# A change to a kernel

A Trainium2 kernel in raw Bass. Each change is traced through the code before it is run; then its result is given, and at the end why.

## The inputs

From the reference program:

~~~python
D_MODEL = 1024
BATCH = 1
SEQ = 512
DEPTH = 2
GRID_W = 64
D_MIX = D_MODEL
ATTN_WIDTH = D_MIX // 2
SSD_WIDTH = D_MIX - ATTN_WIDTH
HEAD_DIM = 64
N_Q_HEADS = ATTN_WIDTH // HEAD_DIM
N_KV_HEADS = 2
KV_WIDTH = N_KV_HEADS * HEAD_DIM
Q_BLOCK = 128
ROPE_THETA = 10000.0
ROPE_AXIS_DIM = HEAD_DIM // 2
SSD_HEAD_DIM = 64
SSD_HEADS = SSD_WIDTH // SSD_HEAD_DIM
SSD_GROUPS = 2
D_STATE = 128
D_CONV = 5
CONV_PAD = D_CONV // 2
CHUNK = 128
CONV_CH = SSD_WIDTH + 2 * SSD_GROUPS * D_STATE
DT_MIN = 0.001
DT_MAX = 0.1
D_IN_PROJ = ATTN_WIDTH + 2 * KV_WIDTH + SSD_WIDTH + CONV_CH + 2 * SSD_HEADS
D_FF = -(-8 * D_MODEL // (3 * 256)) * 256
EPS = 1e-6
DEPTH_2 = 1
HG_HEADS = 8
HG_HEAD_DIM = 128
HG_WIDTH = HG_HEADS * HG_HEAD_DIM
HG_CHUNK = 64
LRU_WIDTH = D_MODEL
LRU_HEADS = 8
LRU_HEAD_DIM = LRU_WIDTH // LRU_HEADS
LRU_CONV = 4
LRU_C = 8.0
CONV_WIDTH = D_MODEL
CONV_KERNEL = 31
N_BRANCH = 3
D_FF_2 = 2816
_first_inputs = second_inputs
_narrow_inputs = second_inputs
def setup_inputs(seed=0):
    out = dict(first_inputs(seed))
    for name, value in second_inputs(seed + 1).items():
        if name != "x":
            out[name + "_2"] = value
    return out
def setup_inputs(seed=0):
    import zlib
    import numpy as np
    out = dict(_drawn_inputs(seed))
    spreads = {}
    factors = {'q_norm_w': 8.0,
     'k_norm_w': 8.0,
     'cv_dw_b_2': 3.15,
     'cv_ln_g_2': 5.155,
     'cv_ln_b_2': 5.108}
    for name, (base, spread) in spreads.items():
        noise = np.random.default_rng([zlib.crc32(name.encode()), seed]).standard_normal(out[name].shape)
        drawn = base * np.exp(spread * noise) if base else spread * noise
        out[name] = __import__('jax').numpy.asarray(drawn.astype(out[name].dtype))
    for name, factor in factors.items():
        out[name] = (out[name] * factor).astype(out[name].dtype)
    return out
~~~

## The kernel

This version passes the check below. Parts that the changes do not touch are left out, as marked.

~~~python
import numpy as np
import concourse.bass as bass
from concourse import mybir
F32 = mybir.dt.float32
F32R = mybir.dt.float32r
U8 = mybir.dt.uint8
ALU = mybir.AluOpType
ACT = mybir.ActivationFunctionType
AX = mybir.AxisListType.X
P = 128
T = 512
D = 1024
DT = 8
FT = 22
NH = 8
CH = 4
RAW = 4
SPL = 4
LOOK = 3
SLOT = 1024
HALVES = (slice(0, T // 2), slice(T // 2, T))
LEVELS = (1, 2, 4, 8, 16, 32, 64)
LAST = len(LEVELS) + 2
TAPS = 31
MIX_PART = {"hf": 1024, "hq": 0, "hg": 3072, "ca": 6144, "cb": 7168}
# ... lines 26 to 31 stand in the diff
ADD_SCALE = (1.0, 1.0, 1.0, 1.0, 0.5, 1.0, 0.5)
AFTER_FFN = {2: 0, 5: 1, 6: 2, 8: 3}
# ... lines 34 to 40 stand in the diff
    **dict.fromkeys(["sq", "hsq", "rsq", "rosq", "csq"], "square"),
    **dict.fromkeys(["root", "hroot", "rroot", "roroot", "croot"], "rooted"),
    **dict.fromkeys(["hlo", "flo", "ylo", "yls"], "xlow"),
    **dict.fromkeys(["hhi", "fhi", "yhi", "yhs"], "xhigh"),
}
def plan():
    s = []
    def fm(name, i, c0, rows=((0, DT),)):
        for r0, nr in rows:
            s.append((name, i, r0, nr, c0, P))
    def tm(name, i, c0):
        for r0 in range(0, DT, 2):
# ... lines 53 to 61 stand in the diff
            fm("w_out", l, j * P)
        for j in range(FT):
            fm("w_gate", l, j * P)
            fm("w_up", l, j * P)
# ... lines 66 to 113 left out
SIGNALS = (
    "act_bsig act_bt act_ca act_cbsig act_chain act_conv0 act_cv0 act_cvout act_cvsilu act_dexp act_half act_spread "
# ... lines 116 to 136 stand in the diff
    "fk": (("act", 1.4),), "qsilu": (("act", 0.69),), "ca": (("act", 0.69),), "gsilu": (("act", 0.69),),
    "cbsig": (("act", 0.69),), "sof": (("act", 1.0),),
    "rosq": (("act", 0.6),), "roroot": (("act", 1.35),), "yhi": (("act", 0.62),), "cv0": (("act", 0.81),),
    "cvout": (("act", 0.62),), "lx": (("act", 0.69),), "gelu": (("act", 0.69),), "xb0": (("act", 0.82),),
    "gact": (("act", 2.0),), "bsig": (("act", 0.69),), "yhs": (("act", 0.62),), "mu": (("act", 0.61),),
# ... lines 142 to 148 stand in the diff
    "yz": (("act", 0.65), ("dve", 0.75)), "max": (("dve", 0.7),), "nrm": (("dve", 0.2),), "prs": (("act", 0.66),),
    "yv": (("act", 0.35), ("dve", 0.35)), "hv": (("dve", 0.75),),
# ... lines 151 to 171 left out
class Order:
    def __init__(self):
        self.slots = plan()
# ... lines 175 to 178 left out
        self.bank, self.after = {}, {}
        self.emptied, self.bank_end, self.held = {b: [] for b in range(8)}, [0.0] * 8, set()
        self.ring = {"main": (0, 1, 2, 3), "side": (4, 5, 6, 7)}
# ... lines 182 to 187 stand in the diff
    def add(self, *step):
        group = GROUP.get(step[0], step[0])
        self.count[group] = self.n[step] = self.count.get(group, 0) + 1
        self.steps.append(step)
        t = self.now
        if FUNCTIONS.get(step[0], self.functions) != self.functions:
            self.functions = FUNCTIONS[step[0]]
            self.engine_end["act"] += 1.28
        for engine, us in TIMES.get(step[0], ()):
            t = self.engine_end[engine] = max(t, self.engine_end[engine]) + us
            if engine == "pe":
                self.now = t
            t += HANDOVER
        self.end[step] = t
        return step
    def take(self, key, ring="main"):
        self.run(lambda: any(b not in self.held for b in self.ring[ring]))
        b = min((b for b in self.ring[ring] if b not in self.held), key=lambda b: self.bank_end[b])
        self.held.add(b)
        self.bank[key], self.after[key] = b, self.emptied[b]
    def free(self, key, *evictions):
        b = self.bank[key]
        self.held.discard(b)
        self.emptied[b] = list(evictions)
        self.bank_end[b] = max(self.end[step] for _, step in evictions)
    def load(self):
        if self.next_load < len(self.slots):
            self.add("load", self.next_load)
            self.next_load += 1
# ... lines 217 to 223 left out
        self.low[k] = self.add("low", k)
        self.load()
    def slot(self, name, i, r0, c0):
        k = self.next_slot
        self.next_slot += 1
        s = self.slots[k]
        assert s[:3] + (s[4],) == (name, i, r0, c0), (s, name, i, r0, c0)
        self.advance()
        self.run(lambda: k in self.low)
        return k
    def release(self):
        self.used += 1
        self.advance()
# ... lines 237 to 244 left out
    def beat(self):
        while any(c[0] <= self.now for c in self.chains):
            self.resume(min(self.chains, key=lambda c: c[0]))
            self.fill(self.now)
        self.fill(self.now)
# ... lines 250 to 263 left out
    def run(self, ready=None):
        while self.chains and not (ready and ready()):
            chain = min(self.chains, key=lambda c: c[0])
            if chain[0] > self.now:
                self.fill(chain[0])
                self.now = max(self.now, chain[0])
            self.resume(chain)
    def until(self, *steps):
        while any(self.end.get(s, self.now + 1) > self.now for s in steps):
            yield 0.1
# ... lines 274 to 276 left out
    def room(self, count=1, ring="side"):
        while sum(b not in self.held and self.bank_end[b] <= self.now for b in self.ring[ring]) < count:
            yield 0.1
    def product(self, p, rhs, name, i, c0, rows=((0, DT),)):
        self.rhs[p] = rhs
        self.take(p)
        for r0, nr in rows:
            k = self.slot(name, i, r0, c0)
            for r in range(nr):
                self.slot_of[p, r0 + r] = (k, r, nr)
                self.add("row", p, r0 + r)
                if r == nr - 1:
# ... lines 289 to 295 stand in the diff
            self.final[p] = self.slot(name, i, 0, c0)
        for r in range(DT):
            if r in needs:
                self.run(lambda: needs[r] in self.n)
            for p, _, _, _ in wanted:
                self.slot_of[p, r] = (self.final[p], r, DT)
                self.add("row", p, r)
# ... lines 303 to 312 stand in the diff
            k = self.slot(name, i, r0, c0)
# ... lines 314 to 324 stand in the diff
        for j in (r0, r0 + 1):
# ... lines 326 to 332 stand in the diff
    def new_x(self, m, j):
        x = self.x_now[j]
        if m != 8:
            self.x["uhi", m, j] = self.x["ulo", m, j] = x
# ... lines 337 to 349 left out
    def mean_square(self, m):
# ... lines 351 to 358 left out
        done = self.add("root", m)
# ... lines 360 to 399 left out
    def last_tile(self, f, down, i, j):
# ... lines 401 to 404 left out
        for r0, nr in ((0, 8), (8, 8), (16, 6)):
# ... lines 406 to 410 left out
        self.final[p] = k
        self.spawn(self.last_half(0))
        for r in range(FT):
            _, i, nr = self.slot_of[p, r]
            self.add("hrow", p, r, 1)
            if i == nr - 1:
                self.release()
            self.beat()
        self.spawn(self.last_half(1))
    def last_half(self, h):
# ... lines 421 to 426 stand in the diff
            self.add("hscale", h, j)
# ... lines 428 to 505 left out
    def conv(self, l, j):
# ... lines 507 to 511 left out
        done = self.add("conv", l, j)
# ... lines 513 to 517 left out
    def to_tokens(self, l):
# ... lines 519 to 528 left out
        for i in (2, 3):
# ... lines 530 to 532 left out
            self.free(("xT", l, i), ("act_xta", self.add("xta", l, i)))
        yield from self.until(("xsilu", l, 5))
        for h in range(2):
            yield from self.room()
# ... lines 537 to 554 stand in the diff
        yield from self.room()
        self.take(("cums", l), "side")
        yield self.add("cums", l)
# ... lines 558 to 561 left out
        for d in range(2):
            done = self.add("xd", l, 0, d)
        yield done
        for n in range(3):
            yield from self.room(2)
            for d in range(2):
                self.take(("st", l, n, d), "side")
                done = self.add("st", l, n, d)
# ... lines 570 to 573 left out
            for d in range(2):
                done = self.add("stadd", l, n, d)
# ... lines 576 to 578 left out
    def ssd_decay(self, l):
        yield from self.until(("rope", l, 4))
        self.add("limits", l)
        for d in range(2):
            for g in range(2):
                yield from self.room()
                self.take(("run", l, d, g), "side")
                run = self.add("run", l, d, g)
# ... lines 587 to 660 left out
    def block1(self, l):
        self.add("tables", l)
        self.spill(l)
        self.advance(SPL)
        if l == 1:
# ... lines 666 to 689 stand in the diff
                raw(2 + t, c * P)
# ... lines 691 to 698 left out
        for chain in (self.ssd_decay, self.ssd_scores, self.ssd_rows):
# ... lines 700 to 911 left out
    def block2(self):
# ... lines 913 to 948 left out
        taken = {"hf": first_gate, "hq": queries, "hg": last_gate, "ca": conv_value, "cb": self.conv_gate}
# ... lines 950 to 981 left out
        self.ffn(3, "ffn2_w_in_2", "ffn2_w_in_2", "ffn2_w_out_2", 0, 2816)
# ... lines 983 to 1016 stand in the diff
        self.block2()
        self.run()
        assert self.next_slot == len(self.slots)
        return self
def build(nc, xkeep, stream, xin, vecs, consts, masks, limits, rope, hbias, gates, out):
# ... lines 1022 to 1033 left out
    WR = sb("WR", 16, [RAW, SLOT])
    WHI = sb("WHI", 32, [SPL, SLOT], F32R)
    WLO = sb("WLO", 48, [SPL, SLOT], F32R)
# ... lines 1037 to 1046 left out
    RSC = sb("RSC", 72.5625, [CH])
# ... lines 1048 to 1051 left out
    HHI = sb("HHI", 84, [DT, T], F32R)
    HLO = sb("HLO", 100, [DT, T], F32R)
    YHI = sb("YHI", 116, [DT, T], F32R)
    YLO = sb("YLO", 132, [DT, T], F32R)
    FHI = sb("FHI", 116, [FT, T], F32R)
    FLO = sb("FLO", 160, [FT, T], F32R)
    RQ = sb("RQ", 0, [4, T])
# ... lines 1059 to 1061 left out
    Z = sb("Z", 156, [CH, T])
    XBC = sb("XBC", 164, [DT, T])
    Q = sb("Q", 180, [4, T])
    KD = sb("KD", 188, [2, T])
    V = sb("V", 192, [CH, P])
# ... lines 1067 to 1071 left out
    DTR = sb("DTR", 206.25, [CH, 16])
# ... lines 1073 to 1099 left out
    YL = sb("YL", 0, [DT, T])
    GHA = sb("GHA", 156, [4, T])
    GHB = sb("GHB", 196, [4, T])
    MLO = sb("MLO", 148, [DT, T], F32R)
    MHI = sb("MHI", 164, [DT, T], F32R)
    CVA = sb("CVA", 148, [2, T])
# ... lines 1106 to 1111 left out
    CU = sb("CU", 164, [DT, T])
    VH = sb("VH", 180, [CH, D])
    MG = sb("MG", 180, [DT, T])
# ... lines 1115 to 1125 left out
    PS = [nc.alloc_psum_tensor(f"PS{i}", [P, 512], F32) for i in range(8)]
    IDN, ONES, BONES, TRIF, TRIB, UP, LOW = (CON[:, i, :] for i in range(7))
# ... lines 1128 to 1134 stand in the diff
    s_gw = [nc.alloc_semaphore(f"s_gw{i}") for i in range(2)]
    s_w = [nc.alloc_semaphore(f"s_w{i}") for i in range(RAW)]
    PRS = (PR[:, 0, :], PR[:, 1, :], SGB[:, 1, :], RQ[:, 3, :], RQ[:, 0, :])
    NORM_COLUMN = (at["nmix", 0], at["nffn", 0], at["nmix", 1], at["nffn", 1], at["fnorm"], at["nf1"], at["nmix2"], at["nf2"], at["nfin"])
    offset = [0]
    for _, _, _, nr, _, ncol in o.slots:
# ... lines 1141 to 1148 left out
        else:
            q.wait_ge(S["act_rooted"], n["root", m])
# ... lines 1151 to 1157 stand in the diff
        hi, lo = WHI[:, k % SPL, 0:size], WLO[:, k % SPL, 0:size]
        return (x.rearrange("p (r c) -> p r c", r=o.slots[k][3]) for x in (hi, lo))
# ... lines 1160 to 1163 left out
    def first_and_last(j, h):
        at_ = j % 2 * T + h
# ... lines 1166 to 1173 left out
    class Waits:
        def __init__(self, engine):
            self.engine, self.passed = engine, {}
        def wait_ge(self, sem, value):
            if self.passed.get(id(sem), 0) < value:
                self.passed[id(sem)] = value
                self.engine.wait_ge(sem, value)
    def weights_split(q, k):
        q.wait_ge(S["dve_low"], n[o.low[k]])
    def emptied(q, key):
        for signal, step in o.after[key]:
            q.wait_ge(S[signal], n[step])
    def done(q, p):
        q.wait_ge(S["pe_slot"], o.final[p] + 1)
    def done_chunk(q, p, c):
# ... lines 1189 to 1195 stand in the diff
            q.wait_ge(s_x[j[0]], 16)
        elif kind == "back":
# ... lines 1198 to 1202 left out
    def tensor_engine(e):
        q = Waits(e)
        def transposes(key, sources, ident=IDN):
            out = PS[o.bank[key]]
            emptied(q, key)
            for i, src in enumerate(sources):
                t = e.transpose(out[:, i * P:(i + 1) * P], src, ident)
            return t
        q.wait_ge(S["dve_warm"], 1)
        for _ in range(3):
            e.matmul(PS[7][:, :], WARM[:, 0:P], WARM[:, :], start=True, stop=True)
        for step in o.steps:
            kind, *a = step
            if kind == "row":
                p, r = a
                k, i, nr = o.slot_of[p, r]
                out = PS[o.bank[p]][:, :]
                hi, lo = weights(k)
                first, final = r == 0, k == o.final[p] and i == nr - 1
# ... lines 1222 to 1226 left out
                if right == "H":
                    xhi, xlo = HHI[:, r, :], HLO[:, r, :]
                    q.wait_ge(S["dve_xlow"], n["hlo", of[0], r])
                elif right == "U":
                    xhi, xlo = HHI[:, r, :], HLO[:, r, :]
                    q.wait_ge(S["dve_ulo"], n["ulo", of[0], r])
                elif right == "split" and of[0] == 3:
                    xhi, xlo = MHI[:, r, :], MLO[:, r, :]
                    q.wait_ge(S["dve_xlow"], n["yls", 3, r])
                elif right == "F":
                    xhi, xlo = FHI[:, r, :], FLO[:, r, :]
                    q.wait_ge(S["dve_xlow"], n["flo", of[0], r])
                else:
                    xhi, xlo = YHI[:, r, :], YLO[:, r, :]
# ... lines 1241 to 1248 left out
                e.matmul(out, hi[:, i, :], xhi, start=first, stop=False)
                e.matmul(out, hi[:, i, :], xlo, start=False, stop=False)
# ... lines 1251 to 1258 stand in the diff
                hi, lo = weights(k)
                out = PS[o.bank[*p, c]][:, :]
                if r0 == 0:
# ... lines 1262 to 1276 stand in the diff
                q.wait_ge(S["dve_acc"], n["acc", m, DT - 2])
                for h in range(2):
                    emptied(q, ("sum", m, h))
                    e.matmul(PS[o.bank["sum", m, h]][:, HALVES[h]], ONES, ACC[:, HALVES[h]], start=True, stop=False)
            elif kind == "hrow":
                p, r, h = a
                k, i, nr = o.slot_of[p, r]
                out, part = PS[o.bank[*p, h]], HALVES[h]
                hi, lo = weights(k)
# ... lines 1286 to 1301 left out
            elif kind == "sum":
# ... lines 1303 to 1313 left out
                e.matmul(PS[o.bank["sum", m, 0]][:, :], ONES, ACC[:, :], start=True, stop=True).then_inc(S["pe_ones"], 1)
            elif kind == "rmm":
                l, t = a
# ... lines 1317 to 1326 stand in the diff
                transposes(step, [XBC[:, i, c * P:(c + 1) * P] for i, c in TOKEN_BLOCKS[b]]).then_inc(S["pe_turn"], 1)
            elif kind == "bT":
                l, h = a
                q.wait_ge(S["act_xsilu"], n["xsilu", l, 5])
                transposes(step, [XBC[:, 4 + i, (2 * h + c) * P:(2 * h + c + 1) * P] for c in range(2) for i in range(2)]
                           ).then_inc(S["pe_turn"], 1)
            elif kind == "cums":
                l, = a
                emptied(q, step)
                q.wait_ge(S["dve_da"], n["dta", l])
# ... lines 1337 to 1504 left out
    def scalar_engine(e):
# ... lines 1506 to 1511 left out
        def inverse_root(dst, src, count, eps, signal):
            settle(e.activation(dst, src, ACT.Ln, bias=eps, scale=1.0 / count))
            e.activation(dst, dst, ACT.Exp, scale=-0.5).then_inc(S[signal], 1)
        functions = LOG_EXP
        e.preload_act_table_set(LOG_EXP)
        q.wait_ge(s_head, 16)
        for step in o.steps:
            kind, *a = step
            if FUNCTIONS.get(kind, functions) != functions:
# ... lines 1521 to 1530 stand in the diff
                if k >= SPL:
                    q.wait_ge(S["pe_slot"], k - SPL + 1)
                e.copy(hi, raw).then_inc(S["act_high"], 1)
            elif kind == "uhi":
# ... lines 1535 to 1538 left out
                e.activation(HHI[:, j, :], X[:, j, :], ACT.Copy, scale=norm_weight(m, j)).then_inc(S["act_uhi"], 1)
# ... lines 1540 to 1575 left out
            elif kind == "hsq":
                h, = a
                q.wait_ge(S["dve_add"], n["hadd", h])
                q.wait_ge(S["dve_acc"], n["acc", 8, DT - 3])
                e.activation(SQ[:, (DT - 1) % 2, HALVES[h]], X[:, DT - 1, HALVES[h]], ACT.Square).then_inc(S["act_square"], 1)
            elif kind == "hroot":
# ... lines 1582 to 1584 left out
                inverse_root(HF[:, 1, HALVES[h]], PS[o.bank["sum", 8, h]][:, HALVES[h]], D, vec("eps"), "act_rooted")
# ... lines 1586 to 1597 stand in the diff
                q.wait_ge(S["dve_gs"], n["gs", f, j])
                e.activation(SQ[:, j % 2, :], SQ[:, j % 2, :], ACT.Silu).then_inc(S["act_silu"], 1)
            elif kind == "fhi":
                f, j = a
                q.wait_ge(S["dve_mul"], n["mul", f, j])
                e.copy(FHI[:, j, :], HF[:, j % 2, :]).then_inc(S["act_xhigh"], 1)
            elif kind == "zsilu":
# ... lines 1605 to 1613 stand in the diff
                e.activation(XBC[:, j, :], PS[o.bank["xbc", l, j]][:, :], ACT.Copy, scale=col(l, "cw", 16 + j)).then_inc(S["act_conv0"], 1)
            elif kind == "xsilu":
                l, j = a
                q.wait_ge(S["dve_conv"], n["conv", l, j])
                e.activation(XBC[:, j, :], XBC[:, j, :], ACT.Silu, bias=col(l, "cb", j)).then_inc(S["act_xsilu"], 1)
# ... lines 1619 to 1637 stand in the diff
                q.wait_ge(S["act_raw"], n["raw", l, 2 + t])
                q.wait_ge(S["dve_xlow"], n["hlo", 2 * l, DT - 1])
                if t > 0:
                    q.wait_ge(S["pe_ones"], n["rmm", l, t - 1])
                e.activation(SGB[:, 0, :], RQ[:, (2 + t) % 4, :], ACT.Square).then_inc(S["act_square"], 1)
            elif kind == "rroot":
                l, t = a
                if t > 0:
                    q.wait_ge(S["dve_rope"], n["rope", l, t - 1])
                q.wait_ge(S["pe_ones"], n["rmm", l, t])
# ... lines 1648 to 1873 left out
            elif kind == "yhs":
                x, j = a
                if x == 1:
                    src = YL[:, j, :]
                    q.wait_ge(S["dve_yl"], n["yl", j])
                    done(q, ("br", 0, 7))
                elif x == 2:
                    src = CU[:, j, :]
                    done(q, ("br", 1, 7))
                    q.wait_ge(S["act_cvsilu"], n["cvsilu", j])
                else:
                    src = MG[:, j, :]
# ... lines 1886 to 1900 left out
            elif kind == "cvsilu":
                j, = a
                q.wait_ge(S["dve_cscale"], n["cscale", j])
                e.activation(CU[:, j, :], CU[:, j, :], ACT.Silu, bias=vec("cvn", j), scale=vec("cvg", j)).then_inc(S["act_cvsilu"], 1)
    def vector_engine(e):
        q = Waits(e)
        e.memset(WARM[:, :], 0.0).then_inc(S["dve_warm"], 1)
# ... lines 1908 to 1911 left out
            q.wait_ge(S["dve_own"], own[0])
# ... lines 1913 to 1922 stand in the diff
                e.tensor_tensor(lo, raw, hi.bitcast(F32), ALU.subtract).then_inc(S["dve_low"], 1)
# ... lines 1924 to 1926 left out
            elif kind == "ulo":
                m, j = a
                q.wait_ge(S["act_uhi"], n["uhi", m, j])
# ... lines 1930 to 1946 left out
                e.tensor_tensor(RS[:, :], RS[:, :], PS[o.bank["sum", 5, 1]][:, :], ALU.mult).then_inc(S["dve_root5"], 1)
# ... lines 1948 to 1999 left out
            elif kind == "hadd":
                h, = a
                part, p = HALVES[h], ("out", ADD_FFN[-1], DT - 1)
# ... lines 2003 to 2012 left out
            elif kind == "hscale":
                h, j = a
                part = HALVES[h]
# ... lines 2016 to 2026 left out
            elif kind == "conv":
                l, j = a
                q.wait_ge(S["act_conv0"], n["conv0", l, j])
                acc, src = XBC[:, j, :], PS[o.bank["xbc", l, j]]
                for k, s in ((0, -2), (1, -1), (3, 1), (4, 2)):
                    lo, hi = max(0, -s), T - max(0, s)
# ... lines 2033 to 2035 left out
                        settle(t)
# ... lines 2037 to 2046 stand in the diff
                l, t = a
                q.wait_ge(s_rope, 32 * (l + 1))
                q.wait_ge(S["act_raw"], n["raw", l, 2 + t])
                q.wait_ge(s_turn[t % 2], 64 * ((3 - t % 2) * l + t // 2 + 1))
                if t > 0:
                    q.wait_ge(S["dve_rope"], n["rope", l, t - 1])
# ... lines 2053 to 2065 left out
                e.tensor_copy(XST[:, 0, :], PS[o.bank["xT", l, b]][:, :]).then_inc(S["dve_xtd"], 1)
# ... lines 2067 to 2083 left out
                e.tensor_tensor(sd[6], sd[4], SD[:, 5, 0, :].unsqueeze(1).to_broadcast([P, CH, 16]), ALU.mult).then_inc(S["dve_da"], 1)
# ... lines 2085 to 2163 left out
                e.tensor_tensor(YA[:, :], YA[:, :], Z[:, c, :], ALU.mult).then_inc(S["dve_gyb"], 1)
# ... lines 2165 to 2175 left out
                e.scalar_tensor_tensor(YLO[:, 4 + i, :], PS[o.bank["zT", l, i]][:, :], col(l, "sn", i), YHI[:, 4 + i, :].bitcast(F32),
                                       ALU.mult, ALU.subtract).then_inc(S["dve_yz"], 1)
# ... lines 2178 to 2230 left out
                e.tensor_tensor(CU[:, j, :], CU[:, j, :], SGA[:, j % 2, :], ALU.mult).then_inc(S["dve_cu"], 1)
# ... lines 2232 to 2252 left out
                    e.tensor_tensor(qk, qk, totals(j, 1), ALU.mult).then_inc(S["dve_up"], 1)
# ... lines 2254 to 2260 left out
                    e.tensor_tensor(x, x, over, ALU.mult).then_inc(S["dve_up"], 1)
# ... lines 2262 to 2265 left out
                    e.tensor_scalar(kk[:, 0:P], kk[:, 0:P], total[:, 1:2], None, ALU.mult).then_inc(S["dve_up"], 1)
# ... lines 2267 to 2309 left out
                e.tensor_scalar(GT[:, :], GT[:, :], -2.0 * TINY, None, ALU.min).then_inc(S["dve_gt"], 1)
                e.tensor_tensor(GI[:, :], GI[:, :], XBS[j % 2][:, :], ALU.mult).then_inc(S["dve_gi"], 1)
# ... lines 2312 to 2314 left out
                e.tensor_tensor(GM[:, :], GM[:, :], GT[:, :], ALU.subtract).then_inc(S["dve_gd"], 1)
# ... lines 2316 to 2367 left out
    def gpsimd_engine(e):
        q = Waits(e)
        for step in o.steps:
# ... lines 2371 to 2399 left out
            elif kind == "rf":
                j, = a
                if j < 2:
                    done(q, ("hf", j))
                    e.memset(SAD[:, j, :, :], 0.0)
                    e.memset(SAC[:, j, :, :], 0.0).then_inc(S["pool_sac"], 1)
    def sync_engine(e):
        q = Waits(e)
        e.dma_start(VEC[:, 0:DT], vecs[:, 0:DT]).then_inc(s_head, 16)
        for step in o.steps:
            kind, *a = step
            if kind == "xin":
                j, = a
                e.dma_start(X[:, j, :], xin[:, j, :]).then_inc(s_x[j], 16)
# ... lines 2414 to 2430 stand in the diff
                    q.wait_ge(S["pe_slot"], o.final["out", 1, 7] + 1)
                e.dma_start(COS[:, :], rope[:, 0:T]).then_inc(s_rope, 16)
                e.dma_start(SIN[:, :], rope[:, T:2 * T]).then_inc(s_rope, 16)
            elif kind == "swap":
                l, t = a
                q.wait_ge(S["act_raw"], n["raw", l, 2 + t])
                if t > 1:
                    q.wait_ge(S["dve_rope"], n["rope", l, t - 2])
                for i in range(0, P, 64):
                    e.dma_start(ROT[i:i + 32, t % 2, :], RQ[i + 32:i + 64, (2 + t) % 4, :]).then_inc(s_turn[t % 2], 16)
# ... lines 2441 to 2470 left out
def shape_constants():
# ... lines 2472 to 2485 left out
    row = (np.arange(T) // 64).astype(np.float32)
# ... lines 2487 to 2491 left out
    rope = np.concatenate([np.cos(ang), sign * np.sin(ang)], 1).astype(np.float32)
    return consts.astype(np.float32), masks, limits, rope
def kernel(**inputs):
# ... lines 2495 to 2497 left out
    a = {k: np.asarray(v) for k, v in inputs.items()}
    pieces = []
# ... lines 2500 to 2506 stand in the diff
    stream = np.concatenate(pieces)
    at, nvec = columns()
    vecs = np.zeros((P, nvec), np.float32)
# ... lines 2510 to 2536 left out
    xin = np.ascontiguousarray(a["x"][0].T.reshape(DT, P, T).transpose(1, 0, 2))
    hbias = np.ascontiguousarray(np.broadcast_to(a["b_in_mix_2"][0, 2048:3072][None, :], (P, D)))
    gates = np.ascontiguousarray(a["lru_gate_w_2"][0].transpose(1, 2, 0, 3).reshape(8, P, 256))
    consts, masks, limits, rope = shape_constants()
    nc = _bacc.Bacc("TRN2", target_bir_lowering=False, num_devices=1)
    arrays, args = {}, []
    for name, v in (("stream", stream), ("xin", xin), ("vecs", vecs), ("consts", consts), ("masks", masks), ("limits", limits),
                    ("rope", rope), ("hbias", hbias), ("gates", gates)):
        arrays[f"in_{name}"] = v
        args.append(nc.dram_tensor(f"in_{name}", v.shape, _mybir.dt.from_np(v.dtype), kind="ExternalInput").ap())
# ... lines 2547 to 2552 left out
~~~

## The check

Each version is built for the chip and then run in the instruction-level simulator with its race detector on. The run must end, and the outputs must be finite and agree with the reference within bounds. A version can fail by a data race, a semaphore race, a deadlock, NaN or inf, wrong values, a read of memory that it has not written, or a refusal by the build. The simulator fills memory that was never written with NaN and refuses most reads of bytes that still belong to an earlier tile. The race detector takes semaphore waits and drains, with what follows from them, as order. Queue order serves between TensorE's matmuls and transposes, except in the row-tile case below; on another engine it does not order a compute instruction's write after an earlier compute instruction's read, whatever the distance. It also counts as data races, when nothing orders them, two engines on one PSUM bank and 32-partition quadrant, reads included; two matmuls from different row tiles of one tiling mode into one bank and quadrant; and two Pool instructions in which different Q7 cores both read or both write the same 16 partitions, the cores being counted from each operand's start partition. A wait on an engine's compute instruction covers its earlier compute instructions. Most reads of SBUF or PSUM bytes last written under another tensor's name are refused, padding included.

## Change 1, to the kernel above

~~~diff
--- before.py
+++ after.py
@@ -26,6 +26,9 @@
 MIX_ORDER = [(what, j + i) for j in range(0, 6, 2) for group in (("hf",), ("hq",), ("hg",), ("ca", "cb")) for i in range(2) for what in group]
 MIX_ORDER += [(what, j) for group in (("hf", "hq", "hg"), ("ca", "cb")) for j in (6, 7) for what in group]
 IN_ORDER = (4, 0, 10, 11, 12, 13, 14, 15, 1, 2, 3, 16, 17)
+TOKEN_COLUMNS = np.concatenate([np.arange(768, 1280), np.arange(640, 768), np.arange(2304, 2320)])
+WIDE = 400
+RESCALED = ({(5, 3): 0, (6, 1): 2, (6, 3): 4, (7, 3): 6}, {(3, 3): 0, (5, 1): 2, (6, 3): 4, (7, 3): 6})
 TINY = 2.0 ** -63
 NORM_FFN = (1, 3, 5, 7)
 ADD_FFN = (1, 3, 4, 6)
@@ -34,7 +37,7 @@
 AFTER_NORM = {1: 2, 3: 5, 5: 6, 7: 8}
 TOKEN_NORM = (0, 2, 6)
 GROUP = {
-    **dict.fromkeys(["dtT", "vT", "xT", "bT", "zT", "pT"], "turn"),
+    **dict.fromkeys(["xT", "bT", "zT", "pT"], "turn"),
     **dict.fromkeys(["add", "hadd"], "add"),
     **dict.fromkeys(["xscale", "hscale"], "xscale"),
     **dict.fromkeys(["sum", "hsum", "rmm", "romm", "cmm", "mean"], "ones"),
@@ -53,9 +56,8 @@
             s.append((name, i, r0, 2, c0, 512))
     down = ((0, 8), (8, 8), (16, 6))
     for l in range(2):
-        tm("w_in", l, 768)
-        fm("w_in", l, 2192)
-        fm("w_in", l, 640)
+        for r in range(DT):
+            s.append(("w_in", l, r, 1, 640, len(TOKEN_COLUMNS)))
         for c in IN_ORDER:
             fm("w_in", l, c * P)
         for j in range(DT):
@@ -116,21 +118,21 @@
     "act_ex act_exp act_fk act_ga act_gact act_gelu act_gln act_gm act_gsilu act_gsq act_high act_lx "
     "act_mu act_prs act_own act_pt act_qsilu act_raw act_root5 act_rooted act_silu act_sof act_square act_tanh act_v act_xb0 "
     "act_xhigh act_uhi act_xsilu act_xta act_yv act_yz act_zsilu dve_acc dve_add dve_cen dve_chain dve_conv dve_cscale "
-    "dve_cu dve_da dve_dt dve_gd dve_gi dve_goff dve_gs dve_gt dve_gyb dve_hv dve_low dve_low0 act_high0 dve_mask "
+    "dve_cu dve_da dve_dt dve_gd dve_gi dve_goff dve_gs dve_gt dve_gyb dve_hv dve_low dve_mask "
     "dve_macc dve_cacc dve_max dve_merge dve_mul dve_nrm dve_own dve_pick dve_runb pe_run dve_rf dve_rf0 "
     "dve_rcs dve_root5 dve_rope dve_ry dve_scale dve_stadd dve_tap dve_ulo dve_w dve_w45 dve_xbt dve_xc dve_xd dve_xlow dve_xscale "
     "dve_xtd pool_ya dve_yl dve_yv dve_yz dve_zout pe_cums pe_dec pe_gates pe_lp pe_off pe_ones pe_pv pe_qk "
-    "pe_ro pe_sc pe_half pe_slot pe_st pe_token pe_turn pe_yb pe_yt act_ytc pool_sac pe_far pe_near dve_up dve_tots dve_warm pe_urow "
+    "pe_ro pe_sc pe_half pe_slot pe_st pe_token pe_turn pe_yb pe_yt act_ytc pool_sac pe_far pe_near dve_up dve_tots dve_warm "
 ).split()
 TIMES = {
-    "row": (("pe", 0.68),), "trow": (("pe", 1.36),), "sum": (("pe", 0.9),), "sumx": (("pe", 0.86),),
-    "rmm": (("pe", 0.86),), "swap": (("sp", 1.8),), "kdup": (("sp", 3.0),), "xT": (("pe", 0.45),), "bT": (("pe", 0.45),), "dtT": (("pe", 0.45),),
-    "vT": (("pe", 0.45),), "zT": (("pe", 0.45),), "cums": (("pe", 0.6),), "st": (("pe", 0.87),), "sc": (("pe", 0.45),),
+    "row": (("pe", 0.68),), "zrow": (("pe", 0.9),), "trow": (("pe", 1.36),), "sum": (("pe", 0.9),), "sumx": (("pe", 0.86),),
+    "rmm": (("pe", 0.86),), "swap": (("sp", 1.8),), "kdup": (("sp", 3.0),), "xT": (("pe", 0.45),), "bT": (("pe", 0.45),),
+    "zT": (("pe", 0.45),), "cums": (("pe", 0.6),), "st": (("pe", 0.87),), "sc": (("pe", 0.45),),
     "run": (("pe", 0.9),), "runa": (("dve", 0.75),), "runb": (("dve", 0.75),), "dec": (("pe", 1.0),), "off": (("pe", 0.87),), "yt": (("pe", 1.75),), "ytc": (("act", 0.6),), "yb": (("pe", 0.45),), "qk": (("pe", 1.2),), "pT": (("pe", 0.45),),
     "pv": (("pe", 0.95),), "lp": (("pe", 0.65),), "near": (("pe", 0.45),), "far": (("pe", 0.9),), "ro": (("pe", 2.1),), "romm": (("pe", 0.86),),
     "gates": (("pe", 1.72),), "mean": (("pe", 0.86),), "cmm": (("pe", 0.86),), "macc": (("dve", 0.7),), "cacc": (("dve", 0.7),),
     "high": (("act", 1.04),), "uhi": (("act", 0.71),), "hhi": (("act", 0.62),), "sq": (("act", 0.61),), "root": (("act", 1.4),),
-    "silu": (("act", 0.6),), "fhi": (("act", 0.62),), "zsilu": (("act", 0.65),), "conv0": (("act", 0.69),),
+    "silu": (("act", 0.6),), "fhi": (("act", 0.62),), "zsilu": (("act", 0.95),), "conv0": (("act", 0.69),),
     "xsilu": (("act", 0.69),), "raw": (("act", 0.61),), "v": (("act", 1.0),), "rsq": (("act", 0.6),),
     "rroot": (("act", 1.35),), "xta": (("act", 0.75),), "bt": (("act", 0.61),), "ex": (("act", 0.7),),
     "dexp": (("act", 0.65),), "gsq": (("act", 1.2),), "exp": (("act", 0.75),), "pta": (("act", 0.6),),
@@ -142,7 +144,7 @@
     "csq": (("act", 0.62),), "croot": (("act", 1.35),), "cvsilu": (("act", 0.81),),
     "low": (("dve", 1.23),), "ulo": (("dve", 0.75),), "scale": (("dve", 0.75),), "hlo": (("dve", 0.7),), "acc": (("dve", 0.7),),
     "gs": (("dve", 0.7),), "mul": (("dve", 0.7),), "flo": (("dve", 0.7),), "add": (("dve", 1.5),), "xscale": (("dve", 0.75),),
-    "conv": (("dve", 3.2),), "dt": (("dve", 0.5),), "rcs": (("dve", 1.5),), "rope": (("dve", 1.4),), "xtd": (("dve", 0.7),),
+    "conv": (("dve", 3.2),), "dt": (("dve", 0.9),), "rcs": (("dve", 1.5),), "rope": (("dve", 1.4),), "xtd": (("dve", 0.7),),
     "dta": (("dve", 0.3), ("act", 0.5), ("dve", 0.2), ("act", 0.3), ("dve", 1.0)), "dte": (("dve", 0.4),),
     "xd": (("dve", 0.7),), "stadd": (("dve", 1.0),), "mask": (("dve", 0.7),), "xc": (("dve", 1.4),),
     "w": (("dve", 0.7),), "ya": (("pool", 1.1),), "goff": (("dve", 1.5),), "gyb": (("dve", 1.5),), "zout": (("dve", 0.7),),
@@ -182,6 +184,7 @@
         self.next_load = self.next_split = self.next_slot = 0
         self.used = 0
         self.slot_of, self.final, self.low, self.rhs, self.token = {}, {}, {}, {}, {}
+        self.tokens = 0
         self.x = {}
         self.x_now = [("xload", j) for j in range(DT)]
         self.chains, self.filler, self.pace = [], [], 0.1
@@ -289,7 +292,7 @@
                     self.release()
                 self.beat()
         self.final[p] = k
-    def product_group(self, rhs, wanted, needs={}, rescaled=None):
+    def product_group(self, rhs, wanted, needs={}):
         for p, name, i, c0 in wanted:
             self.rhs[p] = rhs
             self.take(p)
@@ -303,10 +306,8 @@
                 if r == DT - 1:
                     self.release()
                 self.beat()
-            if rescaled is not None and r % 2:
-                self.rescale(rescaled, p, r - 1)
     def product_tokens(self, p, rhs, name, i, c0, rescaled=None):
-        self.rhs[p], self.token[p] = rhs, len(self.token)
+        self.rhs[p] = rhs
         for c in range(CH):
             self.take((*p, c))
         for r0 in range(0, DT, 2):
@@ -314,11 +315,32 @@
             self.slot_of[p, r0] = k
             for c in range(CH):
                 self.add("trow", p, r0, c)
-                if c == CH - 1:
-                    self.release()
+                self.chunk(p, c)
                 self.beat()
                 if rescaled and (r0 // 2, c) in rescaled:
                     self.rescale(rhs[1], p, rescaled[r0 // 2, c])
+        self.final[p] = k
+    def chunk(self, p, c):
+        if c == CH - 1:
+            self.release()
+        else:
+            self.tokens += 1
+            self.token[p, c] = self.tokens
+    def product_wide(self, p, rhs, name, i, c0, rescaled):
+        self.rhs[p] = rhs
+        for c in range(CH):
+            self.take((*p, c))
+        for b in range(CH // 2):
+            self.take((*p, "rest", b), "side")
+        for r in range(DT):
+            k = self.slot(name, i, r, c0)
+            self.slot_of[p, r] = k
+            for c in range(CH):
+                self.add("zrow", p, r, c)
+                self.chunk(p, c)
+                self.beat()
+                if (r, c) in rescaled:
+                    self.rescale(rhs[1], p, rescaled[r, c])
         self.final[p] = k
     def rescale(self, m, p, r0):
         self.run(lambda: ("root", m) in self.n)
@@ -326,7 +348,7 @@
             self.x["scale", m, j] = self.x_now[j]
             self.add("scale", m, j)
         for j in (r0, r0 + 1):
-            self.after["hhi", m, j] = (p, r0)
+            self.after["hhi", m, j] = (p, j if (p, j) in self.slot_of else r0)
             self.add("hhi", m, j)
         for j in (r0, r0 + 1):
             self.add("hlo", m, j)
@@ -421,6 +443,8 @@
         self.add("hadd", h)
         yield self.add("hsq", h)
         yield from self.added(("sumx", 8))
+        if h == 0:
+            yield 2.5
         yield self.add("hsum", h)
         self.add("hroot", h)
         for j in range(DT):
@@ -537,18 +561,6 @@
             self.take(("bT", l, h), "side")
             yield self.add("bT", l, h)
             self.free(("bT", l, h), ("act_bt", self.add("bt", l, h)))
-    def dt_tokens(self, l):
-        yield from self.until(("raw", l, 0))
-        yield from self.room()
-        self.take(("dtT", l), "side")
-        yield self.add("dtT", l)
-        self.free(("dtT", l), ("dve_dt", self.add("dt", l)))
-    def v_tokens(self, l):
-        yield from self.until(("raw", l, 1))
-        yield from self.room()
-        self.take(("vT", l), "side")
-        yield self.add("vT", l)
-        self.free(("vT", l), ("act_v", self.add("v", l)))
     def ssd_states(self, l):
         yield from self.until(("dt", l))
         yield self.add("dta", l)
@@ -666,24 +678,25 @@
             self.add("w45")
         self.pace = 4.0
         self.spawn(self.mean_square(2 * l))
-        self.product_tokens(("z", l), ("U", 2 * l), "w_in", l, 768)
+        z = ("z", l)
+        self.product_wide(z, ("U", 2 * l), "w_in", l, 640, RESCALED[l])
         self.add("qns", l)
+        dt = self.add("dt", l)
         for c in range(CH):
-            self.free(("z", l, c), ("act_zsilu", self.add("zsilu", l, c)))
+            self.free((*z, c), ("act_zsilu", self.add("zsilu", l, c)))
+        v = self.add("v", l)
+        for b in range(CH // 2):
+            self.free((*z, "rest", b), ("act_zsilu", ("zsilu", l, 2 * b + 1)), ("act_v", v), ("dve_dt", dt))
         def raw(t, c0):
             self.product(("raw", l, t), ("H", 2 * l), "w_in", l, c0)
             taken(t)
         def taken(t):
-            first = {4: ("dtT", l), 5: ("vT", l), 6: ("kdup", l)}.get(t)
-            if first:
-                self.run(lambda: first in self.n)
+            if t == 6:
+                self.run(lambda: ("kdup", l) in self.n)
             self.free(("raw", l, t), ("act_raw", self.add("raw", l, t)))
         self.ring.update(main=(4, 5, 6), side=(0, 1, 2, 3, 7))
-        for chain in (self.dt_tokens, self.v_tokens, self.to_tokens, self.ssd_states, self.attention):
+        for chain in (self.to_tokens, self.ssd_states, self.attention):
             self.spawn(chain(l))
-        self.product_group(("U", 2 * l), [(("raw", l, 0), "w_in", l, 2192), (("raw", l, 1), "w_in", l, 640)], rescaled=2 * l)
-        taken(0)
-        taken(1)
         t = 0
         for c in IN_ORDER:
             if c < 10:
@@ -983,34 +996,25 @@
     def whole(self):
         for i in range(DT):
             self.x["uhi", 0, i] = self.x["ulo", 0, i] = self.x["sq", 0, i] = self.x_now[i]
-        self.add("xin", 0)
-        self.add("load0")
-        self.add("xin", 1)
-        self.load()
-        for j in range(2, DT, 2):
+        for j in range(DT):
             self.add("xin", j)
             self.load()
-            self.add("xin", j + 1)
         self.add("constants")
-        for j in range(0, DT, 2):
+        for j in range(DT):
             self.add("uhi", 0, j)
-            if j == 0:
-                self.add("high0")
-                self.add("ulo", 0, j)
-                self.add("low0")
-            self.add("high", j // 2)
-            self.add("uhi", 0, j + 1)
-            self.low[j // 2] = self.add("low", j // 2)
-            for i in (j, j + 1):
-                if i > 0:
-                    self.add("ulo", 0, i)
-            for kind, i in (("sq", j - 2), ("sq", j - 1), ("acc", j - 2), ("acc", j - 1)):
-                if i > 0 or i == 0 and kind == "sq":
-                    self.add(kind, 0, i)
-        for kind, i in (("sq", DT - 2), ("sq", DT - 1), ("acc", DT - 2), ("acc", DT - 1)):
-            self.add(kind, 0, i)
-        self.next_split = SPL
-        for _ in range(RAW):
+            if j < SPL + 2:
+                self.add("high", j)
+            self.add("ulo", 0, j)
+            if j < SPL + 2:
+                self.low[j] = self.add("low", j)
+            if j > 0:
+                self.add("sq", 0, j - 1)
+            if j > 1:
+                self.add("acc", 0, j - 1)
+        self.add("sq", 0, DT - 1)
+        self.add("acc", 0, DT - 1)
+        self.next_split = SPL + 2
+        for _ in range(2):
             self.load()
         for l in range(2):
             self.block1(l)
@@ -1128,7 +1132,7 @@
     def vec(name, i=0, n=1):
         return VEC[:, at[name] + i:at[name] + i + n]
     S = {name: nc.alloc_semaphore(name) for name in SIGNALS}
-    s_head, s_con, s_rope, s_hb, s_out, s_spill, s_lim, s_part, s_keys = (nc.alloc_semaphore(x) for x in ("s_head", "s_con", "s_rope", "s_hb", "s_out", "s_spill", "s_lim", "s_part", "s_keys"))
+    s_head, s_con, s_rope, s_hb, s_out, s_spill, s_lim, s_keys = (nc.alloc_semaphore(x) for x in ("s_head", "s_con", "s_rope", "s_hb", "s_out", "s_spill", "s_lim", "s_keys"))
     s_turn = [nc.alloc_semaphore(f"s_turn{i}") for i in range(2)]
     s_x = [nc.alloc_semaphore(f"s_x{i}") for i in range(DT)]
     s_back = [nc.alloc_semaphore(f"s_back{i}") for i in range(DT)]
@@ -1151,7 +1155,7 @@
     def col(l, name, i=0, count=1):
         return VEC[:, at[name, l] + i:at[name, l] + i + count]
     def slot_tiles(k):
-        part = slice(0 if k else 512, o.slots[k][3] * o.slots[k][5])
+        part = slice(0, o.slots[k][3] * o.slots[k][5])
         return WR[:, k % RAW, part], WHI[:, k % SPL, part], WLO[:, k % SPL, part]
     def weights(k):
         size = o.slots[k][3] * o.slots[k][5]
@@ -1189,7 +1193,7 @@
         if c == CH - 1:
             q.wait_ge(S["pe_slot"], o.final[p] + 1)
         else:
-            q.wait_ge(S["pe_token"], (CH - 1) * (DT // 2 * o.token[p] + DT // 2 - 1) + c + 1)
+            q.wait_ge(S["pe_token"], o.token[p, c])
     def x_ready(q, made):
         kind, i, *j = made if made[0] != "xload" else (made[0], 0, made[1])
         if kind == "xload":
@@ -1251,8 +1255,6 @@
                 t = e.matmul(out, lo[:, i, :], xhi, start=False, stop=final)
                 if i == nr - 1:
                     t.then_inc(S["pe_slot"], 1)
-                elif p[0] == "raw" and p[2] == 1 and r % 2:
-                    t.then_inc(S["pe_urow"], 1)
             elif kind == "trow":
                 p, r0, c = a
                 k = o.slot_of[p, r0]
@@ -1262,15 +1264,35 @@
                     emptied(q, (*p, c))
                 for i in range(2):
                     r = r0 + i
-                    if c == 0 and k == 0 and i == 0:
-                        q.wait_ge(S["dve_low0"], 1)
-                    elif c == 0:
+                    if c == 0:
                         weights_split(q, k)
                     q.wait_ge(S["dve_ulo"], n["ulo", o.rhs[p][1], r])
                     xhi, xlo = HHI[:, r, c * P:(c + 1) * P], HLO[:, r, c * P:(c + 1) * P]
                     e.matmul(out, xhi, hi[:, i, :], start=r == 0, stop=False)
                     e.matmul(out, xhi, lo[:, i, :], start=False, stop=False)
                     t = e.matmul(out, xlo, hi[:, i, :], start=False, stop=r == DT - 1)
+                t.then_inc(S["pe_slot" if c == CH - 1 else "pe_token"], 1)
+            elif kind == "zrow":
+                p, r, c = a
+                k = o.slot_of[p, r]
+                hi, lo = (w[:, 0, :] for w in weights(k))
+                out, rest = PS[o.bank[*p, c]][:, 0:WIDE], PS[o.bank[*p, "rest", c // 2]]
+                rest = rest[:, 256 * (c % 2):256 * (c % 2) + 256]
+                if r == 0:
+                    emptied(q, (*p, c))
+                    if c % 2 == 0:
+                        emptied(q, (*p, "rest", c // 2))
+                if c == 0:
+                    weights_split(q, k)
+                q.wait_ge(S["dve_ulo"], n["ulo", o.rhs[p][1], r])
+                xhi, xlo = HHI[:, r, c * P:(c + 1) * P], HLO[:, r, c * P:(c + 1) * P]
+                kw = {"skip_group_check": True}
+                e.matmul(out, xhi, hi[:, 0:WIDE], start=r == 0, stop=False)
+                e.matmul(rest, xhi, hi[:, WIDE:], start=r == 0 and c % 2 == 0, stop=False, **kw)
+                e.matmul(out, xhi, lo[:, 0:WIDE], start=False, stop=False)
+                e.matmul(rest, xhi, lo[:, WIDE:], start=False, stop=False, **kw)
+                e.matmul(out, xlo, hi[:, 0:WIDE], start=False, stop=r == DT - 1)
+                t = e.matmul(rest, xlo, hi[:, WIDE:], start=False, stop=r == DT - 1 and c % 2 == 1, **kw)
                 t.then_inc(S["pe_slot" if c == CH - 1 else "pe_token"], 1)
             elif kind == "sumx":
                 m, = a
@@ -1317,10 +1339,6 @@
                 emptied(q, step)
                 q.wait_ge(S["act_square"], n["rsq", l, t])
                 e.matmul(PS[o.bank[step]][:, :], BONES, SGB[:, 0, :], start=True, stop=True).then_inc(S["pe_ones"], 1)
-            elif kind == "dtT" or kind == "vT":
-                l, t = a[0], 0 if kind == "dtT" else 1
-                q.wait_ge(S["act_raw"], n["raw", l, t])
-                transposes(step, [RQ[:, t, c * P:(c + 1) * P] for c in range(CH)]).then_inc(S["pe_turn"], 1)
             elif kind == "xT":
                 l, b = a
                 q.wait_ge(S["act_xsilu"], n["xsilu", l, 3])
@@ -1521,10 +1539,7 @@
                 functions = FUNCTIONS[kind]
                 if functions == LOG_EXP:
                     e.preload_act_table_set(LOG_EXP)
-            if kind == "high0":
-                q.wait_ge(s_part, 16)
-                e.copy(WHI[:, 0, 0:512], WR[:, 0, 0:512]).then_inc(S["act_high0"], 1)
-            elif kind == "high":
+            if kind == "high":
                 k, = a
                 raw, hi, lo = slot_tiles(k)
                 q.wait_ge(s_w[k % RAW], 16 * (k // RAW + 1))
@@ -1586,12 +1601,7 @@
             elif kind == "hhi":
                 m, j = a
                 q.wait_ge(S["dve_scale"], n["scale", m, j])
-                if m == 6:
-                    q.wait_ge(S["pe_slot"], o.slot_of[o.after[step]] + 1)
-                elif j < DT - 2:
-                    q.wait_ge(S["pe_urow"], 3 * (m // 2) + j // 2 + 1)
-                else:
-                    q.wait_ge(S["pe_slot"], o.final["raw", m // 2, 1] + 1)
+                q.wait_ge(S["pe_slot"], o.slot_of[o.after[step]] + 1)
                 e.copy(HHI[:, j, :], HF[:, j % 2, :]).then_inc(S["act_xhigh"], 1)
             elif kind == "silu":
                 f, j = a
@@ -1605,9 +1615,11 @@
                 l, c = a
                 if c == 0:
                     q.wait_ge(s_spill, 16 * (l + 1))
-                done_chunk(q, ("z", l), c)
+                done_chunk(q, ("z", l), c | 1)
                 q.wait_ge(S["act_rooted"], n["root", 2 * l])
-                e.activation(Z[:, c, :], PS[o.bank["z", l, c]][:, :], ACT.Silu, scale=RSC[:, c:c + 1]).then_inc(S["act_zsilu"], 1)
+                rest = PS[o.bank["z", l, "rest", c // 2]][:, 256 * (c % 2):256 * (c % 2) + T - WIDE]
+                e.activation(Z[:, c, 0:WIDE], PS[o.bank["z", l, c]][:, 0:WIDE], ACT.Silu, scale=RSC[:, c:c + 1])
+                e.activation(Z[:, c, WIDE:T], rest, ACT.Silu, scale=RSC[:, c:c + 1]).then_inc(S["act_zsilu"], 1)
             elif kind == "conv0":
                 l, j = a
                 done(q, ("xbc", l, j))
@@ -1619,19 +1631,16 @@
             elif kind == "raw":
                 l, t = a
                 done(q, ("raw", l, t))
-                if t == 4:
-                    q.wait_ge(S["pe_turn"], n["dtT", l])
-                elif t == 5:
-                    q.wait_ge(S["pe_turn"], n["vT", l])
-                elif t == 6:
+                if t == 6:
                     q.wait_ge(s_keys, 64 * (l + 1))
                 e.copy(RQ[:, t % 4, :], PS[o.bank["raw", l, t]][:, :]).then_inc(S["act_raw"], 1)
             elif kind == "v":
                 l, = a
-                q.wait_ge(S["pe_turn"], n["vT", l])
+                done(q, ("z", l))
                 q.wait_ge(S["act_rooted"], n["root", 2 * l])
                 for c in range(CH):
-                    t = e.activation(V[:, c, :], PS[o.bank["vT", l]][:, c * P:(c + 1) * P], ACT.Copy, scale=RSC[:, c:c + 1])
+                    at_ = 256 * (c % 2) + T - WIDE
+                    t = e.activation(V[:, c, :], PS[o.bank["z", l, "rest", c // 2]][:, at_:at_ + P], ACT.Copy, scale=RSC[:, c:c + 1])
                 t.then_inc(S["act_v"], 1)
             elif kind == "rsq":
                 l, t = a
@@ -1913,10 +1922,7 @@
         q.wait_ge(s_head, 16)
         for step in o.steps:
             kind, *a = step
-            if kind == "low0":
-                q.wait_ge(S["act_high0"], 1)
-                e.tensor_tensor(WLO[:, 0, 0:512], WR[:, 0, 0:512], WHI[:, 0, 0:512].bitcast(F32), ALU.subtract).then_inc(S["dve_low0"], 1)
-            elif kind == "low":
+            if kind == "low":
                 k, = a
                 raw, hi, lo = slot_tiles(k)
                 q.wait_ge(S["act_high"], n["high", k])
@@ -2037,10 +2043,11 @@
                 t.then_inc(S["dve_conv"], 1)
             elif kind == "dt":
                 l, = a
-                q.wait_ge(S["pe_turn"], n["dtT", l])
+                done(q, ("z", l))
                 q.wait_ge(S["act_rooted"], n["root", 2 * l])
                 for c in range(CH):
-                    t = e.scalar_tensor_tensor(DTR[:, c, :], PS[o.bank["dtT", l]][:, c * P + 112:c * P + 128], RSC[:, c:c + 1],
+                    at_ = 256 * (c % 2) + 240
+                    t = e.scalar_tensor_tensor(DTR[:, c, :], PS[o.bank["z", l, "rest", c // 2]][:, at_:at_ + 16], RSC[:, c:c + 1],
                                                col(l, "dtb", 0, 16), ALU.mult, ALU.add)
                 t.then_inc(S["dve_dt"], 1)
             elif kind == "rcs":
@@ -2414,17 +2421,13 @@
             elif kind == "constants":
                 e.dma_start(VEC[:, DT:nvec], vecs[:, DT:nvec]).then_inc(s_con, 16)
                 e.dma_start(CON[:, :, :], consts).then_inc(s_con, 16)
-            elif kind == "load0":
-                src = stream[0:P * 2 * 512].rearrange("(p n) -> p n", p=P)
-                e.dma_start(WR[:, 0, 0:512], src[:, 0:512]).then_inc(s_part, 16)
             elif kind == "load":
                 k, = a
                 if k >= RAW:
                     q.wait_ge(S["dve_low"], n[o.low[k - RAW]])
                 size = o.slots[k][3] * o.slots[k][5]
                 src = stream[offset[k]:offset[k] + P * size].rearrange("(p n) -> p n", p=P)
-                part = slice(0 if k else 512, size)
-                e.dma_start(WR[:, k % RAW, part], src[:, part]).then_inc(s_w[k % RAW], 16)
+                e.dma_start(WR[:, k % RAW, 0:size], src).then_inc(s_w[k % RAW], 16)
             elif kind == "tables":
                 l, = a
                 if l > 0:
@@ -2500,7 +2503,8 @@
     for name, i, r0, nr, c0, ncol in plan():
         w = a[name]
         w = w[0, i] if name == "w_branch_2" else w[i]
-        w = w[r0 * P:(r0 + nr) * P, c0:c0 + ncol]
+        w = w[r0 * P:(r0 + nr) * P]
+        w = w[:, TOKEN_COLUMNS] if ncol == len(TOKEN_COLUMNS) else w[:, c0:c0 + ncol]
         if name == "w_in" and c0 < 640:
             w = w.reshape(-1, 2, 64)[:, :, PAIRED].reshape(-1, ncol)
         pieces.append(w.reshape(nr, P, ncol).transpose(1, 0, 2).reshape(-1))
~~~

### Trace

**Step 1. Hunks in order.**
- Constants: `TOKEN_COLUMNS`, `WIDE = 400`, `RESCALED`; `dtT`/`vT` leave the "turn" group.
- `plan()`: eight one-row slots of `w_in`, 656 columns, replace the z, dt and v slots.
- `SIGNALS`/`TIMES`: `dve_low0`, `act_high0`, `pe_urow` go; `zrow` gets a time.
- `Order`: a `tokens` counter, `chunk`, `product_wide`, `product_group` without rescale; `rescale` keys on row j; a 2.5 delay in `last_half`.
- `dt_tokens`/`v_tokens` removed. `block1` adds `dt`, four `zsilu`, `v`, and frees four z banks and two "rest" banks.
- `whole()`: new start order, six slots split up front. `s_part` and the `load0`/`high0`/`low0` handlers go.
- `done_chunk`: direct token value. PE gains `zrow`. ACT: `hhi`, `zsilu`, `raw`, `v`. DVE: `dt`. Sync: whole-slot loads. Host: gathers columns.

**Step 2. Columns and slot size.** The gather gives 512 + 128 + 16 = 656 columns, below `SLOT` 1024. Part one is 0:400. The rest is 256 wide: z 400:512 sits at 0:112, v at 112:240, dt at 240:256. Reads: `T - WIDE` = 112 for zsilu, `256 * (c % 2) + 112` for v, `256 * (c % 2) + 240` for dt. The old dt read took 2192 + 112 = 2304, the same columns as now. Host reordering applies only for `c0 < 640`, and 640 is not. The slot assertion compares ("w_in", l, r, 640) on both sides. The layout agrees.

**Step 3. Accumulation bits in the rest bank.** For r = 0, c = 0 the rest matmul has start true and clears the bank's bits. It writes 0:256. For c = 1, start is false on columns 256:512, whose bits are clear, so it overwrites. No later start falls in that bank: r = 0, c = 2 uses the other rest bank. The PSUM page of the Trainium skill describes exactly this idiom with disjoint columns. Each output stays within one bank of 512 fp32. Values are right here.

**Step 4. Start-up: can the loads lock?** Sync issues xin 0, load 0, ..., xin 4, load 4. Load 4 waits for low 0, which needs uhi 0, high 0 and ulo 0, all from data already issued. Load 5 waits for low 1, load 7 for low 3; low 3 needs x 3, already issued. ACT's high 4 waits `pe_slot` >= 1: PE finishes slot 0 with low 0 and ulo 0, both earlier in their queues. High 5 waits `pe_slot` >= 2, needing ulo 1 and low 1. The two final loads, 8 and 9, wait for low 4 and low 5. No cycle appears. `advance` is left out; six splits and ten loads keep the distance RAW = 4.

**Step 5. Rescaling HHI under PE reads.** For l = 0, (5,3) rescales rows 0 and 1, (6,1) rows 2 and 3, (6,3) rows 4 and 5, (7,3) rows 6 and 7. `hhi` waits `pe_slot` >= `slot_of[p, j]` + 1, the slot of row j, all of whose four chunks have then been read. For row 7, `slot_of[p, 7]` is set and slot 7 was released before the rescale. For l = 1, (3,3) rewrites rows 0 and 1 after slots 0 and 1. In `product_tokens` an odd j is not a key, so r0's slot is used, which covers both rows. The removed `pe_urow` wait is replaced.

**Step 6. Tokens.** `token[p, c]` ends with the value at r = 7. `done_chunk(q, ("z", l), c | 1)` waits for chunk 1 for c = 0 and 1, and for `final + 1` for c = 2 and 3. The increment sits on the rest matmul, the last of its chunk. So ACT does not read rest bank 0 while PE still writes it.

**Step 7. RQ and X.** RQ begins at 0. Raw 4 and raw 5 lost waits whose partners, the dtT and vT transposes reading RQ 0 and 1, are gone too. The spill wait precedes raw on ACT through zsilu 0, and `hhi` for rows 6 and 7 carries `dve_scale` before it. Nothing new is exposed there.

**Step 8. Who reads the rest banks, and when?** The old dt and v each had a bank of their own (`dtT`, `vT`). Now three steps read each rest bank:
- ACT zsilu: waits `done_chunk(..., c | 1)`, `act_rooted`, and the spill at c = 0; reads `PS[rest, c // 2]` at 0:112 or 256:368.
- ACT v: waits `done(q, ("z", l))` and `act_rooted`; reads both rest banks.
- DVE dt: `done(q, ("z", l))` and `act_rooted` for root 2l; reads both rest banks at 240:256 and 496:512, all 128 partitions.

Question: does anything put dt before or after the ACT reads? dt has no wait on `act_zsilu` or `act_v`. zsilu and v have no wait on `dve_dt`. An indirect path could come through the preceding steps: DVE's last hlo follows `hhi` for row 7 on ACT, but that `hhi` stands before zsilu 0 in ACT's stream, so it orders nothing after it. `dve_dt` appears in the bank's eviction list, awaited by the next PE user. That list protects a later writer and not these readers from each other.

**Step 9. Run by hand, l = 0.** PE finishes r = 7, c = 3 and raises `pe_slot`. ACT does hhi 6, hhi 7, then zsilu 0 (z bank 0, then rest 0), zsilu 1 (rest 0), zsilu 2 and 3 (rest 1), then v with two reads per rest bank. DVE does hlo 6, hlo 7, qns where its engine applies, then dt: two reads of rest 0, two of rest 1. Both streams are released by the same completions, and ACT spends several microseconds on those banks, so dt falls inside that stretch. The columns are disjoint, but the PSUM page says two engines on one bank and quadrant collide, ScalarE read with VectorE read included. The check counts this as a data race. The `qns` handler is not printed; its step is added before dt and zsilu, and no printed line makes it wait for either.

**Step 10. Remaining places.** V at 192 lies over FLO; the down product's reads precede z on PE, and v waits for z to finish. The next takers of the rest banks wait for zsilu, v and dt. `Z` is fully written by the two activations, 0:400 and 400:512, and the later increment covers the first.

**Step 11. Weighing.** Arithmetic, columns, accumulation bits and start-up order all hold. The one fault is DVE's dt and ACT's zsilu and v reading the same two rest banks with no ordering, present already in the first block. The forecast is a PSUM bank conflict reported as a data race.

Verdict before the run: it fails with a data race (chance of passing: 7 in 100).

### Result

The version failed with a data race.

~~~text
PsumBankConflict: PSUM bank conflict (core 0): DVE READ(PS4) and the earlier Activation READ(PS4) both use PSUM bank 4, partitions 0-31, and nothing orders them: the earlier instruction is Activation instruction #49 and engine DVE is only synchronized with Activation instructions through #39.
Prior Instruction I-19962 : ACT Activation out=[dt.float32@V_82_set+128:[[512, 128], [1, 128]]] in=[dt.float32@PS4_set+368:[[512, 128], [1, 128]], 0, dt.float32@RSC_63_set+1:[[4, 128], [1, 1]], 0] func=ActivationFunctionType.Copy 
Current Instruction I-15352 : DVE TensorScalarPtr wait:S[pe_slot]>=8 out=[dt.float32@DTR_88_set:[[64, 128], [1, 16]]] in=[dt.float32@PS4_set+240:[[512, 128], [1, 16]], dt.float32@RSC_63_set:[[4, 128], [1, 1]], dt.float32@VEC_54_set+72:[[702, 128], [1, 16]]] op0=AluOpType.mult reverse0=False op1=AluOpType.add reverse1=False apply_transpose=False is_tensor_scalar_addr=False is_scalar_tensor_tensor=True is_tensor_tensor_scan=False negate_second_output=False 
~~~

## Trying a fix

Step 8 already found it. PS4 is the rest bank of chunks 0 and 1: Activation's read at +368 is `v` with c = 1, DVE's at +240 is `dt` with c = 0, held only by `wait:S[pe_slot]>=8`. A wait on `act_v` orders `dt` after all reads on ACT.

~~~diff
--- before.py
+++ after.py
@@ -2046,4 +2046,5 @@
                 done(q, ("z", l))
                 q.wait_ge(S["act_rooted"], n["root", 2 * l])
+                q.wait_ge(S["act_v"], n["v", l])
                 for c in range(CH):
                     at_ = 256 * (c % 2) + 240
~~~

`v` follows the four `zsilu` steps on ACT, so its count covers every ACT read of both rest banks, in both blocks. Only those `zsilu` steps are added between `dt` and `v`, and their waits concern earlier steps, so no cycle arises. The next PE writer already awaits all three readers. The remaining risk is a second fault behind the first, in the new start-up or in left-out lines that use the tokens or the removed steps. Chance of passing: 82 in 100.

The patched version passed the check.

The wait on `act_v` cures the fault in both blocks and keeps the packed banks; the overlap of `dt` with the `zsilu` and `v` reads is given up. The code of `dt` also calls `q.wait_ge(S["act_rooted"], n["root", 2 * l])`, which orders it after no read of a rest bank. The patched version was not run on a chip.

## Why change 1 failed

The rule goes by bank and 32-partition quadrant, whichever columns are touched. The check applies it, and the PSUM page of the Trainium skill states it, reads included. Formerly `dtT` and `vT` were separate takes, each read by one engine, and the next taker of a bank waited for that reader.

A chip would be harmed when the reads overlap: the PSUM page measured error 1004 and wrong data for ScalarE reads against VectorE reads. This kernel was not run on one.

The trace in hindsight. The forecast before the run was right. Step 8 decided it, by listing the readers of each rest bank and finding no wait between `dt` and `zsilu` or `v`. Step 9 carried it to l = 0. The result settles the doubt whether `hhi` or any unseen path orders the two engines. Step 9 leaned on the unprinted `qns` handler and step 4 on the unprinted `advance`; the race did not depend on the latter. The patched version keeps the column layout, the accumulation scheme and the start-up order that steps 2 to 4 examined, and passes with them.

To carry over. When results that had PSUM banks of their own are packed into one bank, list every reader by engine and look for waits that order, directly or through other steps, each pair on different engines that shares a 32-partition quadrant of the bank. Disjoint columns and a common wait on the producer do not order the readers, and an eviction list only protects the next writer.
